# A change to a kernel

A Trainium2 kernel in raw Bass for eight cores. Each change is traced through the code before it is run; then its result is given, and at the end why.

## The inputs

From the reference program:

~~~python
D_MODEL = 1024
BATCH = 1
SEQ = 1024
DEPTH = 1
CTX_LEN = 256
GRID_W = 64
MLA_HEADS = 16
QK_NOPE = 64
QK_ROPE = 32
V_DIM = 64
Q_LORA = 256
KV_LORA = 128
ROPE_PAIRS = QK_ROPE // 4
ROPE_BASE = 10000.0
Q_BLOCK = 128
ATTN_SCALE = (QK_NOPE + QK_ROPE) ** -0.5
D_INNER = 2 * D_MODEL
SSM_HEAD_DIM = 64
SSM_HEADS = D_INNER // SSM_HEAD_DIM
SSM_GROUPS = 8
D_STATE = 128
D_CONV = 5
CHUNK = 128
CONV_DIM = D_INNER + 2 * SSM_GROUPS * D_STATE
D_FF = 4 * D_MODEL
N_MOD = 6
EPS = 1e-6
IN_SPLITS = (Q_LORA, KV_LORA, QK_ROPE, D_INNER, CONV_DIM, 2 * SSM_HEADS, D_MODEL, D_MODEL)
D_IN_PROJ = Q_LORA + KV_LORA + QK_ROPE + D_INNER + CONV_DIM + 2 * SSM_HEADS + 2 * D_MODEL
kernel_name = "hybrid_mla_ssd_dit_block"
~~~

The reference program's inputs, by name, type and shape, before any split over the cores:

~~~text
x: float32 [1, 1024, 1024]
c: float32 [1, 1024]
ctx: float32 [1, 256, 1024]
c_ctx: float32 [1024]
norm1_g: float32 [1, 1024]
norm2_g: float32 [1, 1024]
w_mod: float32 [1, 1024, 6144]
b_mod: float32 [1, 6144]
w_in: float32 [1, 1024, 8672]
q_a_g: float32 [1, 256]
w_uq: float32 [1, 256, 1536]
kv_a_g: float32 [1, 128]
w_ukv: float32 [1, 128, 2048]
qk_q_g: float32 [1, 96]
qk_k_g: float32 [1, 96]
conv_w: float32 [1, 5, 4096]
conv_b: float32 [1, 4096]
dt_bias: float32 [1, 2, 32]
a_log: float32 [1, 2, 32]
d_skip: float32 [1, 2, 32]
ssm_norm_g: float32 [1, 2048]
w_proj_a: float32 [1, 1024, 1024]
w_proj_b: float32 [1, 2048, 1024]
w_out: float32 [1, 1024, 1024]
w_mlp1: float32 [1, 1024, 4096]
w_mlp2: float32 [1, 4096, 1024]
~~~

## The kernel

This version passes the check below. Parts that the changes do not touch are left out, as marked.

~~~python
from contextlib import ExitStack
import numpy as np
import concourse.bass as bass
from concourse import mybir
F32 = mybir.dt.float32
F32R = mybir.dt.float32r
ALU = mybir.AluOpType
ACT = mybir.ActivationFunctionType
AX_X = mybir.AxisListType.X
CORES = 8
P = 128
D = 1024
KD = D // P
NLAT, NCTX = 1024, 256
NTOK = NLAT + NCTX
LT, CT = NLAT // P, NCTX // P
NT = LT + CT
OWN = CT
# ... lines 19 to 24 stand in the diff
QL, KVL = 256, 128
DI = 2 * D
SH, GROUPS, DS = 32, 8, 128
R = SH // GROUPS
HP = DI // SH
GC = DI // GROUPS
TAPS = 5
PAD = TAPS // 2
# ... lines 33 to 40 left out
COL_C = COL_B + GROUPS * DS
COL_DT = COL_C + GROUPS * DS
COL_GA = COL_DT + 2 * SH
# ... lines 44 to 47 left out
K_IDENT, K_MASKS, K_EDGE, K_SCAN = 0, P, 5 * P, 5 * P + 2 * NT * PAD
K_ALL = K_SCAN + NT * 2
def bcast(ap, *shape):
    return ap.to_broadcast([ap.shape[0], *shape])
class Chain:
    def __init__(self, eng, sem):
        self.eng, self.sem, self.n = eng, sem, 0
# ... lines 55 to 65 left out
    def sem(self, name):
        return self.nc.alloc_semaphore(name=name)
def root(pool, step, out, squares, width, minus_half):
    step(pool.tensor_scalar(squares, squares, 1.0 / width, EPS, ALU.mult, ALU.add))
    return pool.tensor_tensor(out, squares, minus_half[:, 0:out.shape[-1]], ALU.pow)
def split(eng, lo, raw, hi):
    return eng.tensor_tensor(lo, raw, hi, ALU.subtract)
# ... lines 73 to 76 left out
RANGES = tuple((t, t + 2) for t in range(0, NT, 2))
# ... lines 78 to 81 left out
def norm_in(k, block, keep, hH, hL, hown, load_more, raw, raw_in):
# ... lines 83 to 85 left out
    with ExitStack() as st:
        sb = lambda n, s, dt=F32: k.sb(st, n, s, dt)
        sem = lambda n: k.sem("n_" + n)
# ... lines 89 to 100 left out
        ps = k.banks(st, "ps_norm")
# ... lines 102 to 131 left out
        def _(pe):
# ... lines 133 to 151 left out
            def turn_rows(b):
                pe.wait_ge(row_ok, b + 1)
                if b == 0:
                    pe.wait_ge(sel_ok, 1)
                for c in range(4):
                    j = 4 * b + c
                    ins = pe.matmul(ps[:, 2, 2 * j:2 * j + 2], mrow[:, b % 2, c * P:(c + 1) * P], sel[:], start=True, stop=True)
                ins.then_inc(mod_turned, 1)
# ... lines 160 to 186 left out
        def _(dve):
# ... lines 188 to 190 left out
            dve.tensor_reduce(sel[:], ident.rearrange("p (j s) -> p s j", j=P // QUAD)[:, 0:2], AX_X, ALU.add).then_inc(sel_ok, 1)
# ... lines 192 to 209 left out
            dve.tensor_tensor(s, s, bcast(n1[:].unsqueeze(2), KD, 2), ALU.mult).then_inc(mod_ok, 1)
# ... lines 211 to 245 left out
        def rounded(act, r):
# ... lines 247 to 250 left out
            if r == own:
                act.activation(hown[:, :, PAD:PAD + P], h[:, :, OWN % 2 * P:(OWN % 2 + 1) * P], ACT.Copy).then_inc(own_ok, 1)
            if r == after:
                c0 = (OWN + 1) % 2 * P
                act.activation(hown[:, :, PAD + P:], h[:, :, c0:c0 + PAD], ACT.Copy).then_inc(own_ok, 1)
            if r == before:
                act.activation(hown[:, :, 0:PAD], h[:, :, 2 * P - PAD:], ACT.Copy).then_inc(own_ok, 1)
            act.activation(hH[:, :, columns(r)], h, ACT.Copy).then_inc(hi_ok, 1)
# ... lines 259 to 276 left out
XW_RING = 4
# ... lines 278 to 281 left out
SEG_ALL = TURN_ALL = (0, 1, 2)
# ... lines 283 to 298 left out
def ssd_params(k, st):
    sb = lambda n, s: k.sb(st, n, s)
    return ([sb(n, [P, 2 * SH]) for n in ("bias", "nega")]
            + [sb("skip2", [P, 2, SH]), sb("conv", [P, GROUPS, 4, TAPS + 1]), sb("gains", [P, GROUPS, 2]), sb("gT", [P, 3]), sb("gr", [P, ROPE])])
# ... lines 303 to 309 left out
def ssd(k, block, norm, params, par_in, keep, hH, hL, hown, cqT, ckvT, kr, uT, raw, raw_in, wH, wL):
    nc, io, last = k.nc, k.io, Handed()
# ... lines 312 to 316 left out
    scan = const[:, K_SCAN:K_ALL]
    N = NT * 2 * SH
    with ExitStack() as st:
        sb = lambda n, s, dt=F32: k.sb(st, n, s, dt)
        sem = lambda n: k.sem("s_" + n)
        xw = sb("xw", [P, XW_RING, 2 * GC])
        tk = sb("tk", [P, NT, GC + DS])
        wc = sb("wc", [P, KD, P])
        ones = sb("ones", [P, P])
        skip = sb("skip", [P, SH])
        W = sb("W", [P, NT, 2, SH])
        DT, EA = (sb(n, [P, 2, SH]) for n in ("DT", "EA"))
        DA = [sb(n, [P, 2, SH], F32R) for n in ("DAH", "DAL")]
# ... lines 330 to 334 left out
        H = sb("H", [P, 2 * GC])
        EC = sb("EC", [P, R * P])
        both = sb("both", [P, 2, R * P])
        sr = [sb(n, [P, 2, R * P], F32R) for n in ("srH", "srL")]
        cbm = ones
        xo = sb("xo_s", [P, GC])
        t1 = sb("t1", [P, 2, GC])
        xd = sb("xd", [P, GC])
        zs = sb("zs", [P, 2, GC])
        u = sb("u", [P, GC])
        ss = sb("ss_s", [P, 3, 2 * NT + 1])
        ssu = sb("ss_u", [P, 3])
        ps = k.banks(st, "ps_ssd")
        v, m, e, l, u_t, dA = (tk[:].rearrange("p t n -> p (t n)")[:, j * N:(j + 1) * N] for j in range(6))
        cs = xw[:].rearrange("p s n -> p (s n)")[:, 0:NT * KV_W].rearrange("p (t n) -> p t n", t=NT)
        cq = xw[:].rearrange("p s n -> p (s n)")[:, NT * KV_W:NT * KV_W + QL]
# ... lines 351 to 353 left out
        junk = t1[:, 0]
        wc_in, rope_in, hi_ok, lo_ok, first_used = sem("wc_in"), sem("rope_in"), sem("hi_ok"), sem("lo_ok"), sem("first_used")
        ring_mm, ring_ev, dt_ev = sem("ring_mm"), sem("ring_ev"), sem("dt_ev")
        turn_mm, turn_ev = sem("turn_mm"), sem("turn_ev")
# ... lines 358 to 364 stand in the diff
        chain_v, chain_a, chain_p = sem("chain_v"), sem("chain_a"), sem("chain_p")
        h = (hH, hL)
        w = (wH, wL)
        def piece(i, k_rows):
            return [t[:, i % FRONT_SPLIT].rearrange("p (k n) -> p k n", k=k_rows) for t in w]
        def wait_piece_used(eng, i):
            if i == 0:
                eng.wait_ge(first_used, 1)
            elif i < SMALL_ITEMS:
                eng.wait_ge(ring_mm, NT)
            elif i < SMALL_ITEMS + CQ_ITEMS:
# ... lines 376 to 379 left out
                    eng.wait_ge(ring_mm, job_of(g, j, len(SEGS) - 1) + 1)
                else:
                    eng.wait_ge(z_mm, g + 1)
        def per_head(ap, n=R):
# ... lines 384 to 389 stand in the diff
        def _(sp):
            def load(i):
                sp.wait_ge(lo_ok, i - FRONT_RAW + 1)
                sp.dma_start(raw[:, i % FRONT_RAW], io["w_front"][i]).then_inc(raw_in[i % FRONT_RAW], 16)
            for i in range(FRONT_RAW, SMALL_ITEMS + CQ_ITEMS):
                load(i)
            for g in range(GROUPS):
# ... lines 397 to 406 left out
        def _(pe):
# ... lines 408 to 425 left out
            def small():
                last = len(RANGES) - 1
                for r, (t0, t1) in enumerate(RANGES):
# ... lines 429 to 431 left out
                    for t in (t0, t1 - 1):
                        ring(t)
                        if r < last or t == t0:
                            for a, b in SMALL_PARTS[:2]:
                                small_part(t, a, b)
                        if t == t0 and r < last:
                            norm.turn_pair(r + 1)
                    norm.wait_split(pe, r)
                    if r < last:
# ... lines 441 to 459 left out
            def stream(g, ct, segs=SEG_ALL):
                i = item_of(g, ("xs0", "xs1", "B")[ct])
                pe.wait_ge(lo_ok, i + 1)
                wp = piece(i, KD)
                for seg in segs:
                    tok, width = SEGS[seg]
                    o = ring(job_of(g, ct, seg))
                    for kk in range(KD):
                        for a, b in PARTS:
                            ins = pe.matmul(o[:, 0:width], wp[a][:, kk], h[b][:, kk, tok:tok + width],
                                            start=kk == 0 and (a, b) == PARTS[0], stop=kk == KD - 1 and (a, b) == PARTS[-1])
                    ins.then_inc(ring_mm, 1)
# ... lines 472 to 477 left out
            def z_own(g):
                if g >= 1:
                    pe.wait_ge(z_ev, g)
                    pe.wait_ge(cbm_ok, g)
                for half, what in enumerate(("z0", "z1")):
# ... lines 483 to 485 left out
                    for kk in range(KD // 2):
                        k_all = half * KD // 2 + kk
                        for a, b in PARTS:
                            ins = pe.matmul(ps[:, 3, 0:GC], h[a][:, k_all, OWN * P:(OWN + 1) * P], wp[b][:, kk],
# ... lines 490 to 500 left out
            def decays():
# ... lines 502 to 504 left out
                for d, (end, own) in enumerate(((SLOW, UP), (SUP, LOW))):
                    pe.matmul(ps[:, 6 + d, 0:NT * SH], masks[:, end], three(dA)[:, :, d], start=True, stop=False)
                    pe.matmul(ps[:, 6 + d, 0:NT * SH], ones[:], three(u_t)[:, :, d], start=False, stop=True)
                    pe.matmul(ps[:, 6 + d, NT * SH:(NT + 1) * SH], masks[:, own], three(dA)[:, OWN, d], start=True, stop=True).then_inc(dec_mm, 1)
            def turn_rows(g, ct, cuts=TURN_ALL):
                what = ("xs0", "xs1", "B")[ct]
                pe.wait_ge(xb_ok, 4 * g + ct + 1)
                row = cv[:, (3 * g + ct) % 2]
                for j in cuts:
                    t0, t1_ = TURN_CUTS[j]
                    o = turn_bank(what, g, j)
                    for t in range(t0, t1_):
                        ins = pe.transpose(o[:, (t - t0) * P:(t - t0 + 1) * P], row[:, t * P:(t + 1) * P], ident)
                    ins.then_inc(turn_mm, 1)
            def state(g, begin=0, end=len(STATE_TILES)):
                if g >= 1 and begin == 0:
                    pe.wait_ge(t1_ok, g)
                for n in range(begin, end):
                    t = STATE_TILES[n]
                    if n == 0 or t in (TURN_CUTS[1][0], TURN_CUTS[2][0]):
# ... lines 525 to 547 stand in the diff
            def own_y(g):
                pe.wait_ge(ec_ok, g + 1)
                pe.wait_ge(xo_ok, g + 1)
                for r in range(R):
                    ins = pe.matmul(ps[:, 7, r * P:(r + 1) * P], EC[:, r * P:(r + 1) * P], xo[:, r // 2 * P:(r // 2 + 1) * P], start=True, stop=True)
                ins.then_inc(y_mm, 1)
            def turn_u(g):
# ... lines 555 to 561 left out
            for g in range(GROUPS):
                stream(g, 0, (0, 1))
                if g >= 2:
                    turn_u(g - 2)
                if g >= 1:
                    turn_rows(g - 1, 2, (0, 1))
                stream(g, 0, (2,))
                if g >= 1:
                    turn_rows(g - 1, 2, (2,))
                    state(g - 1, 0, STATE_FIRST)
                stream(g, 1, (0,))
                if g >= 1:
                    state(g - 1, STATE_FIRST)
                stream(g, 1, (1, 2))
# ... lines 576 to 586 stand in the diff
                    z_own(g)
                c_own(g)
                if g >= 1:
                    own_y(g - 1)
                turn_rows(g, 1, (0, 1))
# ... lines 592 to 598 stand in the diff
            def hi(i):
                act.wait_ge(raw_in[i % FRONT_RAW], 16 * (i // FRONT_RAW + 1))
                if i >= FRONT_SPLIT:
                    wait_piece_used(act, i - FRONT_SPLIT)
                act.activation(wH[:, i % FRONT_SPLIT], raw[:, i % FRONT_RAW], ACT.Copy).then_inc(hi_ok, 1)
            def rows_in(g, ct, segs=SEG_ALL):
                for seg in segs:
# ... lines 606 to 610 left out
                    act.activation(pre[:, tok // P:(tok + width) // P, PAD:PAD + P],
                                   ps[:, n % 3, 0:width].rearrange("p (t n) -> p t n", n=P), ACT.Copy).then_inc(ring_ev, 1)
            def c_in(g):
                n = job_of(g, 3)
                act.wait_ge(ring_mm, n + 1)
                if g >= 1:
# ... lines 617 to 626 stand in the diff
                act.activation(row, row, ACT.Silu).then_inc(xb_ok, 1)
            def turned(*job):
                n = TURN[job]
                act.wait_ge(turn_mm, n + 1)
                return ps[:, 4 + n % 2]
            def rows_turned(g, ct, cuts=TURN_ALL):
                what = ("xs0", "xs1", "B")[ct]
                if g == 0 and ct == 0:
                    act.wait_ge(tab_ok, 1)
                if g >= 1 and ct == 0:
                    act.wait_ge(xd_ok, g)
                if g >= 1 and ct == 2:
                    act.wait_ge(st_mm, len(STATE_TILES) * g)
                for j in cuts:
                    t0, t1_ = TURN_CUTS[j]
                    o = turned(what, g, j)
                    act.activation(tk[:, t0:t1_, ct * P:(ct + 1) * P], o[:, 0:(t1_ - t0) * P].rearrange("p (t n) -> p t n", n=P),
                                   ACT.Copy).then_inc(turn_ev, 1)
# ... lines 645 to 650 left out
            def compressed_norm():
                step(act.activation(junk, cq, ACT.Square, accum_out=ss[:, 0, 2 * NT:]))
                for cols, width in ((slice(0, NT), KVL), (slice(NT, 2 * NT), ROPE), (slice(2 * NT, 2 * NT + 1), QL)):
                    step(act.activation(ss[:, 1, cols], ss[:, 0, cols], ACT.Ln, bias=eps[:], scale=1.0 / width))
                act.activation(ss[:, 2], ss[:, 1], ACT.Exp, scale=-0.5).then_inc(rs_c, 1)
            def compressed_out():
                for j in range(3):
                    o = turned("ckv", 0, j)
                    n_kv = min(4, NT - 4 * j)
                    ins = act.activation(ckvT[:, 4 * j * P:(4 * j + n_kv) * P], o[:, 0:n_kv * P], ACT.Copy, scale=gT[:, 2:3])
                    for c in range(4 - n_kv):
                        ins = act.activation(cqT[:, c], o[:, (n_kv + c) * P:(n_kv + c + 1) * P], ACT.Copy, scale=gT[:, c:c + 1])
                    ins.then_inc(turn_ev, 1)
            def tables():
                for d in range(2):
                    act.wait_ge(dec_mm, d + 1)
                    act.activation(W[:, :, d], ps[:, 6 + d, 0:NT * SH].rearrange("p (c h) -> p c h", c=NT), ACT.Exp)
                    act.activation(EA[:, d], ps[:, 6 + d, NT * SH:(NT + 1) * SH], ACT.Exp).then_inc(act_ok, 1)
            def own_decay(g):
                act.wait_ge(seg_mm, g + 1)
                if g >= 1:
                    act.wait_ge(y_mm, g)
                act.activation(EC[:], ps[:, 7], ACT.Exp).then_inc(e_ok, 1)
# ... lines 674 to 678 left out
            def u_out(g):
                o = turned("u", g, 0)
                for c in range(2):
                    ins = act.activation(uT[:, 2 * g + c], o[:, c * P:(c + 1) * P], ACT.Copy, scale=gains[:, g, c:c + 1])
                ins.then_inc(turn_ev, 1)
            def z_in(g):
# ... lines 685 to 687 left out
                act.activation(zs[:, g % 2], ps[:, 3, 0:GC], ACT.Silu).then_inc(z_ev, 1)
# ... lines 689 to 711 left out
            act.activation(cq, ps[:, JOB_CQ % 3, 0:QL], ACT.Copy).then_inc(ring_ev, 1)
# ... lines 713 to 719 left out
            for g in range(GROUPS):
# ... lines 721 to 734 left out
                    compressed_out()
                silu(g, 0)
                rows_in(g, 1)
# ... lines 738 to 748 stand in the diff
                    hi(item_of(g + 1, "xs0"))
                c_in(g)
                rows_turned(g, 1, (0, 1))
                z_in(g)
                rows_turned(g, 1, (2,))
                if g + 1 < GROUPS:
# ... lines 755 to 760 left out
            last.rows_turned, last.own_decay, last.own_norm, last.u_out, last.state_out = rows_turned, own_decay, own_norm, u_out, state_out
        @block.vector
        def _(dve):
            step = Chain(dve, chain_v)
            four = lambda a: a.rearrange("p (c d h) -> p c d h", c=NT, d=2)
            def small_out(t):
# ... lines 767 to 769 left out
                dve.tensor_tensor(v[:, t * 2 * SH:(t + 1) * 2 * SH], o[:, KV_W:KV_W + 2 * SH], bias[:], ALU.add).then_inc(dt_ev, 1)
            def tables_first():
# ... lines 772 to 779 left out
                dve.tensor_tensor(skip[:], skip2[:, 0], skip2[:, 1], ALU.add)
                dve.wait_ge(act_ok, 2)
                step(dve.tensor_scalar(u_t, e, 1.0, -1.0, ALU.add, ALU.add))
                step(dve.tensor_scalar(v, u_t, 0.0, None, ALU.is_equal))
                step(dve.tensor_tensor(u_t, u_t, v, ALU.add))
                step(dve.reciprocal(u_t, u_t))
                dve.wait_ge(act_ok, 3)
                step(dve.tensor_tensor(l, l, v, ALU.add))
                step(dve.tensor_tensor(l, l, e, ALU.mult))
                step(dve.tensor_tensor(l, l, u_t, ALU.mult))
                step(dve.tensor_tensor(m, l, m, ALU.add))
                step(dve.tensor_tensor(dA.rearrange("p (c h) -> p c h", c=NT), m.rearrange("p (c h) -> p c h", c=NT),
                                       bcast(nega[:].unsqueeze(1), NT, 2 * SH), ALU.mult))
                step(dve.tensor_tensor(per_head(e, 2 * NT), per_head(dA, 2 * NT), bcast(scan.unsqueeze(2), 2 * NT, SH), ALU.mult))
                step(dve.memset(u_t, 0.0))
                total, over = four(e), four(u_t)
                fwd = [t for t in reversed(STATE_TILES)]
                bwd = [t for t in STATE_TILES if t > OWN] + [0, 1]
                for n in range(1, len(STATE_TILES)):
                    for d, order in enumerate((fwd, bwd)):
                        ins = dve.tensor_tensor(over[:, order[n], d], over[:, order[n - 1], d], total[:, order[n - 1], d], ALU.add)
# ... lines 801 to 804 left out
            def compressed_scale():
                dve.wait_ge(rs_c, 1)
                dve.tensor_tensor(cs[:, :, 0:KVL], cs[:, :, 0:KVL], bcast(ss[:, 2, 0:NT].unsqueeze(2), NT, KVL), ALU.mult)
                dve.tensor_scalar(cq, cq, ss[:, 2, 2 * NT:], None, ALU.mult).then_inc(sc_ok, 1)
                step(dve.tensor_tensor(kr[:], cs[:, :, KVL:], bcast(ss[:, 2, NT:2 * NT].unsqueeze(2), NT, ROPE), ALU.mult))
                step(dve.tensor_tensor(kr[:], kr[:], bcast(gr[:].unsqueeze(1), NT, ROPE), ALU.mult))
# ... lines 811 to 813 left out
                for hf in range(2):
                    step(dve.tensor_tensor(halves(kb)[:, :, hf], halves(kr[:, CT:])[:, :, 1 - hf], halves(rope[:, 1])[:, :, hf], ALU.mult))
                step(dve.tensor_tensor(kr[:, CT:], ka, kb, ALU.add))
            def tables_last():
# ... lines 818 to 824 stand in the diff
                    if g >= 1:
                        dve.wait_ge(yo_mm, g)
                    out, tap_at = cvC[:], lambda j: preC[:, j:j + P]
                else:
# ... lines 829 to 835 left out
                cw = conv[:, g, ct]
                step(dve.tensor_scalar(out, tap_at(0), cw[:, 0:1], cw[:, TAPS:TAPS + 1], ALU.mult, ALU.add))
                for tap in range(1, TAPS):
                    ins = dve.scalar_tensor_tensor(out, tap_at(tap), cw[:, tap:tap + 1], out, ALU.mult, ALU.add)
# ... lines 840 to 845 stand in the diff
                    dve.wait_ge(ec_ok, g)
                dve.tensor_copy(cbm[:], ps[:, 3, GC:GC + P]).then_inc(cbm_ok, 1)
            def own_coefficients(g):
                dve.wait_ge(cbm_ok, g + 1)
                dve.wait_ge(e_ok, g + 1)
                dve.wait_ge(mix_ok, g + 1)
                step(dve.tensor_tensor(EC[:], EC[:], both[:, 0], ALU.mult))
                dve.tensor_tensor(per_head(EC[:]), per_head(EC[:]), bcast(cbm[:].unsqueeze(1), R, P), ALU.mult).then_inc(ec_ok, 1)
# ... lines 854 to 856 left out
                for d in range(2):
                    ins = dve.tensor_tensor(per_head(t1[:, d]), per_head(ps[:, 6, d * GC:(d + 1) * GC]),
                                            bcast(EA[:, d, g * R:(g + 1) * R].unsqueeze(2), R, HP), ALU.mult)
                ins.then_inc(t1_ok, 1)
            def own_gated(g):
# ... lines 862 to 866 left out
                dve.tensor_tensor(quads(u[:]), y_cols(ps[:, 7]), quads(xd[:]), ALU.add).then_inc(y_read, 1)
                dve.wait_ge(y_read, g + 1)
                dve.wait_ge(z_ev, g + 1)
                dve.tensor_tensor(u[:], u[:], zs[:, g % 2], ALU.mult).then_inc(u_ok, 1)
            def own_scaled(g):
# ... lines 872 to 887 left out
            dve.memset(pre[:, 0, 0:PAD], 0.0)
            dve.memset(pre[:, 1, PAD + P:], 0.0).then_inc(pads, 1)
            tables_first()
            compressed_scale()
# ... lines 892 to 902 stand in the diff
                    own_gated(g - 1)
# ... lines 904 to 910 stand in the diff
            def lo(i):
                pool.wait_ge(hi_ok, i + 1)
                split(pool, wL[:, i % FRONT_SPLIT], raw[:, i % FRONT_RAW], wH[:, i % FRONT_SPLIT]).then_inc(lo_ok, 1)
            def halos(g, ct):
# ... lines 915 to 917 left out
                last, first, n = slice(P, P + PAD), slice(PAD, 2 * PAD), NT - 1
                pool.tensor_tensor(pre[:, CT + 1:, 0:PAD], pre[:, CT:n, last], edge[:, 0, CT + 1:], ALU.mult)
                pool.tensor_tensor(pre[:, CT, 0:PAD], pre[:, n, last], edge[:, 0, CT], ALU.mult)
                pool.tensor_tensor(pre[:, 1, 0:PAD], pre[:, 0, last], edge[:, 0, 1], ALU.mult)
# ... lines 922 to 928 left out
            def weighted(g):
                for j in range(3):
                    pool.wait_ge(turn_ev, TURN["xs1", g, j] + 1)
                pool.wait_ge(tab_ok, 1)
                for n, t in enumerate(STATE_TILES):
# ... lines 934 to 940 stand in the diff
                    ins.then_inc(xw_ok, 1)
            def own_x(g):
                if g >= 1:
                    pool.wait_ge(y_mm, g)
                own = per_head(tk[:, OWN, 0:GC])
                pool.tensor_copy(xo[:], tk[:, OWN, 0:GC]).then_inc(xo_ok, 1)
                if g >= 1:
                    pool.wait_ge(y_read, g)
                pool.tensor_tensor(per_head(xd[:]), own, bcast(skip[:, g * R:(g + 1) * R].unsqueeze(2), R, HP), ALU.mult).then_inc(xd_ok, 1)
            def mixed(g):
                if g >= 1:
                    pool.wait_ge(ec_ok, g)
                for d in range(2):
                    ins = pool.tensor_tensor(per_head(both[:, d]), bcast(DT[:, d, g * R:(g + 1) * R].unsqueeze(2), R, P),
                                             bcast(masks[:, (UP, LOW)[d]].unsqueeze(1), R, P), ALU.mult)
                step(ins)
                pool.tensor_tensor(both[:, 0], both[:, 0], both[:, 1], ALU.add).then_inc(mix_ok, 1)
            def masked(g):
                if g >= 1:
                    pool.wait_ge(seg_mm, g)
                for part in range(2):
                    for d in range(2):
                        ins = pool.tensor_tensor(per_head(sr[part][:, d]), bcast(DA[part][:, d, g * R:(g + 1) * R].unsqueeze(2), R, P),
                                                 bcast(masks[:, (UP, LOW)[d]].unsqueeze(1), R, P), ALU.mult)
                ins.then_inc(sr_ok, 1)
            def own_sum(g):
                pool.wait_ge(t1_ok, g + 1)
                pool.wait_ge(xd_ok, g + 1)
                step(pool.tensor_tensor(xd[:], xd[:], t1[:, 0], ALU.add))
                pool.tensor_tensor(xd[:], xd[:], t1[:, 1], ALU.add).then_inc(s2_ok, 1)
            def own_root(g):
                pool.wait_ge(usq_ok, g + 1)
                root(pool, step, ssu[:, 1:2], ssu[:, 0:1], GC, keep["minus_half"]).then_inc(rs_ok, 1)
            lo(0)
            lo(1)
            for r in range(1, len(RANGES)):
                norm.root_pair(r)
            for i in range(SMALL_ITEMS, SMALL_ITEMS + CQ_ITEMS + 3):
                lo(i)
            for g in range(GROUPS):
# ... lines 981 to 986 left out
                lo(item_of(g, "z0"))
# ... lines 988 to 991 left out
                lo(item_of(g, "z1"))
# ... lines 993 to 1002 left out
        def wait_streams(eng):
            eng.wait_ge(z_mm, GROUPS)
        def wait_ring(eng):
            eng.wait_ge(ring_ev, job_of(GROUPS - 1, 3) + 1 - NT)
        def wait_over(eng):
            eng.wait_ge(turn_ev, TURN["u", GROUPS - 1, 0] + 1)
        def wait_own_x(eng):
            eng.wait_ge(xd_ok, GROUPS)
        last.wait_own_x = wait_own_x
        last.wait_streams, last.wait_ring, last.wait_over = wait_streams, wait_ring, wait_over
# ... lines 1013 to 1025 left out
def pair_jobs(p):
    ahead = [("proj", p + AHEAD, j) for j in range(NT // 2)] if p + AHEAD < PAIRS else [None] * (NT // 2)
    turns = [("turn", p + 1, h, j) for h in range(2) for j in range(3)] if p + 1 < PAIRS else [None] * 6
# ... lines 1029 to 1047 left out
def attention(k, block, mixer, keep, cqT, ckvT, kr, attT, modrows, tail_raw, tail_in):
# ... lines 1049 to 1051 left out
    with ExitStack() as st:
        sb = lambda n, s, dt=F32: k.sb(st, n, s, dt)
        sem = lambda n: k.sem("a_" + n)
# ... lines 1055 to 1074 left out
        ps = k.banks(st, "ps_a")
# ... lines 1076 to 1111 left out
        def _(sp):
            mixer.wait_streams(sp)
# ... lines 1114 to 1118 left out
            mixer.wait_over(sp)
# ... lines 1120 to 1129 left out
        def _(pe):
# ... lines 1131 to 1203 left out
            g = GROUPS - 1
            mixer.wait_ring(pe)
            q_proj(0)
            q_proj(1)
            mixer.own_decays(g)
            mixer.turn_rows(g, 2)
            mixer.state(g, 0, STATE_FIRST)
            q_proj(2)
            mixer.state(g, STATE_FIRST)
            mixer.turn_u(g - 1)
# ... lines 1214 to 1219 stand in the diff
            mixer.own_y(g)
            pe.wait_ge(q_ok, 1)
            for j in range(HEADS // 4):
# ... lines 1223 to 1226 left out
            mixer.turn_u(g)
            for j in range(NT // 2):
                if j == 3:
                    mixer.wait_over(pe)
# ... lines 1231 to 1253 left out
        def projected(eng, copy, p, j, sem_ev):
            o = taken(eng, "proj", p, j).rearrange("p (t n) -> p t n", t=2)
            tiles = slice(2 * j, 2 * j + 2)
# ... lines 1257 to 1263 left out
        def _(act):
            step = Chain(act, chain_a)
            g = GROUPS - 1
            mixer.wait_streams(act)
            def q_out(j):
                act.activation(qv[:, j * 512:(j + 1) * 512], taken(act, "q", j), ACT.Copy).then_inc(ev_a, 1)
            q_out(0)
            q_out(1)
            mixer.rows_turned(g, 2)
            mixer.own_decay(g)
            act.activation(ckv[0][:], ckvT[:], ACT.Copy).then_inc(hi_ok, 1)
            act.wait_ge(wkv_in, 16)
            act.activation(wkv[0][:].rearrange("p a n -> p (a n)"), wkv_raw, ACT.Copy).then_inc(hi_ok, 1)
# ... lines 1277 to 1299 left out
            def q_turned(j):
                o = taken(act, "qturn", j)
                act.activation(QT[0:QKD, 4 * j:4 * j + 4], o[0:QKD].rearrange("p (h n) -> p h n", h=4), ACT.Copy, scale=gT[0:QKD, 0:1]).then_inc(ev_a, 1)
            def key_turned(p, h, j):
                o = taken(act, "turn", p, h, j)
                t0, t1 = SCORE_CUTS[j]
                act.activation(KT[0:QKD, p % 2, h, t0 * P:t1 * P], o[0:QKD, 0:(t1 - t0) * P], ACT.Copy, scale=gT[0:QKD, 1:2]).then_inc(ev_a, 1)
# ... lines 1307 to 1313 left out
            def late_product(n, i):
# ... lines 1315 to 1318 left out
                act.activation(prod[:, i], late[:, x % LATE_RING, 0], ACT.Copy, scale=act_c[:, 2 * i, 0:1]).then_inc(prod_ok, 1)
# ... lines 1320 to 1365 left out
        def _(dve):
            step = Chain(dve, chain_v)
            g = GROUPS - 1
            mixer.wait_streams(dve)
# ... lines 1370 to 1377 left out
            def q_reduce():
# ... lines 1379 to 1381 left out
                dve.tensor_reduce(ssq[:, 0, HEADS:], rows2[:, :, NOPE:], AX_X, ALU.add).then_inc(qred_ok, 1)
            rows = qv.rearrange("p (h x) -> p h x", h=HEADS)
            rot = rows[:, :, NOPE:]
            def q_scale_rotated():
                dve.wait_ge(qrs_ok, 1)
                dve.wait_ge(par_in, 48)
                step(dve.tensor_tensor(rot, rot, bcast(ssq[:, 0, HEADS:].unsqueeze(2), HEADS, ROPE), ALU.mult))
                step(dve.tensor_tensor(rot, rot, bcast(gr[:].unsqueeze(1), HEADS, ROPE), ALU.mult))
            def q_scale():
                dve.tensor_tensor(qa, rot, bcast(rope[:, 0].unsqueeze(1), HEADS, ROPE), ALU.mult)
                halves = lambda a: a.rearrange("p h (x e y) -> p h x e y", x=2, e=2)
                table = rope[:, 1].rearrange("p (x e y) -> p x e y", x=2, e=2)
                for x in range(2):
                    for e in range(2):
                        ins = dve.tensor_tensor(halves(qb)[:, :, x, e], halves(rot)[:, :, x, 1 - e], bcast(table[:, x, e].unsqueeze(1), HEADS, ROPE // 4), ALU.mult)
                step(ins)
                dve.tensor_tensor(rows[:, :, 0:NOPE], rows[:, :, 0:NOPE], bcast(ssq[:, 0, 0:HEADS].unsqueeze(2), HEADS, NOPE), ALU.mult)
                dve.tensor_tensor(rot, qa, qb, ALU.add).then_inc(q_ok, 1)
                dve.wait_ge(q_ok, 1)
            def key_reduce(p):
# ... lines 1402 to 1404 left out
                dve.tensor_reduce(ssk[:, 0], sq[:].rearrange("p (n x) -> p n x", x=NOPE), AX_X, ALU.add).then_inc(red_ok, 1)
# ... lines 1406 to 1423 left out
            def late_product(n, i):
                x = LATE_ITEMS * n + i
                dve.wait_ge(prod_ok, x + 1)
                dve.scalar_tensor_tensor(prod[:, i], late[:, x % LATE_RING, 1], act_c[:, 2 * i + 1, 0:1], prod[:, i], ALU.mult, ALU.add).then_inc(both_ok, 1)
            def late_row(n):
# ... lines 1429 to 1431 left out
                dve.tensor_tensor(modrows[:, n], o, modrows[:, n], ALU.add).then_inc(ev_v, 1)
# ... lines 1433 to 1439 left out
                    if AEMPTY[AJOB[(name, *which)]][0] == "v":
                        mine[name](*which)
            q_reduce()
# ... lines 1443 to 1448 stand in the diff
            key_reduce(1)
            mixer.own_gated(g)
            dve.wait_ge(lo_v, 1)
            dve.memset(vst[:, :, :, 1].rearrange("p s t x -> p (s t) x"), 1.0).then_inc(one_ok, 1)
            mixer.own_scaled(g)
            mixer.wait_own_x(dve)
# ... lines 1455 to 1460 left out
            mixer.wait_over(dve)
# ... lines 1462 to 1490 left out
        def _(pool):
            g = GROUPS - 1
            step = Chain(pool, chain_p)
            mixer.masked(g)
            mixer.mixed(g)
            mixer.own_root(g - 1)
            mixer.weighted(g)
            mixer.own_x(g)
# ... lines 1499 to 1507 left out
            def key_scale(p):
# ... lines 1509 to 1511 left out
                pool.tensor_tensor(kst[:].rearrange("p t h x -> p (t h) x")[:, :, 0:NOPE], kn[:, p % KN_RING].rearrange("p t h x -> p (t h) x"),
                                   bcast(ssk[:, 1].unsqueeze(2), 2 * NT, NOPE), ALU.mult).then_inc(kst_ok, 1)
            def late_part(n):
                if n >= 1:
                    pool.wait_ge(job_mm, AJOB["late", n - 1] + 1)
                for i in range(1, LATE_ITEMS):
# ... lines 1518 to 1520 left out
                    pool.tensor_tensor(part, prod[:, 0] if i == 1 else part, prod[:, i], ALU.add).then_inc(part_ok, 1)
            pool.wait_ge(qred_ok, 1)
            mixer.wait_own_x(pool)
# ... lines 1524 to 1569 left out
def tail(k, block, mixer, att, keep, hown, uT, attT, modrows, raw_kept, raw_in):
# ... lines 1571 to 1573 left out
    with ExitStack() as st:
        sb = lambda n, s, dt=F32: k.sb(st, n, s, dt)
        sem = lambda n: k.sem("e_" + n)
# ... lines 1577 to 1591 left out
        ps = k.banks(st, "ps_e")
# ... lines 1593 to 1613 left out
        def _(sp):
# ... lines 1615 to 1622 left out
            for half in range(HALVES):
                cols = slice(half * 512, half * 512 + 512)
                sp.wait_ge(out_ok, half + 1)
                sp.dma_start(io["out"][:, cols], x1[:, cols]).then_inc(stored, 16)
# ... lines 1627 to 1706 left out
        def _(act):
            next_hi = 0
            def hi_to(upto):
                nonlocal next_hi
                while next_hi < min(upto, len(TAIL)):
# ... lines 1712 to 1715 left out
                    act.activation(w[:, n % TAIL_SPLIT, 0], raw(n), ACT.Copy).then_inc(hi_ok, 1)
# ... lines 1717 to 1719 left out
            def turned_hi(n, dst, bank):
                act.wait_ge(turned, n + 1)
                act.activation(dst, ps[:, bank].rearrange("p (j n) -> p j n", n=P), ACT.Copy).then_inc(thi, 1)
            def first_hi(x):
# ... lines 1724 to 1727 left out
                if x == 0:
                    att.wait_keys_used(act)
                    act.activation(ho[0][:], hown[:, :, PAD:PAD + P], ACT.Copy).then_inc(st_hi, 1)
# ... lines 1731 to 1736 left out
            mixer.wait_over(act)
            act.activation(at[0][:], attT[:], ACT.Copy).then_inc(st_hi, 1)
            for g, name in enumerate(("ga", "gb")):
                for half in range(HALVES):
# ... lines 1741 to 1743 left out
                    if (name, half) == ("ga", 1):
                        act.activation(uu[0][:], uT[:], ACT.Copy).then_inc(st_hi, 1)
# ... lines 1746 to 1773 left out
        def _(dve):
# ... lines 1775 to 1802 left out
            for half in range(HALVES):
# ... lines 1804 to 1806 left out
                cols = slice(half * 512, half * 512 + 512)
# ... lines 1808 to 1813 left out
            for half in range(HALVES):
                lo_before("wb", half, 7)
                done(dve, "wb", half, 7)
                cols = slice(half * 512, half * 512 + 512)
                step(dve.tensor_tensor(sig[:, 2 + half], ps[:, 6 + half], sig[:, 2 + half], ALU.mult))
                dve.tensor_tensor(mg[:, cols], mg[:, cols], sig[:, 2 + half], ALU.add).then_inc(mg_ok, 1)
# ... lines 1820 to 1824 left out
            for half in range(HALVES):
                lo_before("wo", 0, 3) if half == 0 else lo_to(TAIL["wo", 1, 3] + NORM_AHEAD)
                done(dve, "wo", half, 3)
                cols = slice(half * 512, half * 512 + 512)
                step(dve.tensor_tensor(x1[:, cols], ps[:, 2 + half], gate1[:, cols], ALU.mult))
                dve.tensor_tensor(x1[:, cols], x1[:, cols], xo[:, cols], ALU.add).then_inc(x1_ok, 1)
            for half in range(HALVES):
                cols = slice(half * 512, half * 512 + 512)
# ... lines 1833 to 1835 left out
            for half in range(HALVES):
                cols = slice(half * 512, half * 512 + 512)
                dve.scalar_tensor_tensor(mg[:, cols], mg[:, cols], ss[:, 2:3], shift2[:, cols], ALU.mult, ALU.add).then_inc(xn_ok, 1)
# ... lines 1839 to 1855 left out
            for half in range(HALVES):
                cols = slice(half * 512, half * 512 + 512)
                step(dve.tensor_tensor(mg[:, cols], ps[:, 4 + half], gate2[:, cols], ALU.mult))
                dve.tensor_tensor(x1[:, cols], x1[:, cols], mg[:, cols], ALU.add).then_inc(out_ok, 1)
# ... lines 1860 to 1865 left out
def build(nc, io):
    k = Ctx(nc, io)
    with ExitStack() as top:
# ... lines 1869 to 1875 left out
        with nc.Block() as block:
            with ExitStack() as st:
# ... lines 1878 to 1882 left out
                mixer = ssd(k, block, norm, params, params_in, keep, hH, hL, hown, cqT, ckvT, kr, uT, raw, raw_in, wH, wL)
# ... lines 1884 to 1891 left out
def _constants(core):
# ... lines 1893 to 1898 left out
    scan = np.zeros((NT, 2), np.float32)
# ... lines 1900 to 1904 left out
    flat = np.concatenate([edge.ravel(), scan.ravel()])
# ... lines 1906 to 1973 left out
def program(inputs, nc):
# ... lines 1975 to 1977 left out
    io = {n[3:]: nc.dram_tensor(n, a.shape, F32, kind="ExternalInput").ap() for n, a in maps[0].items()}
    io["out"] = nc.dram_tensor("out_0", (P, D), F32, kind="ExternalOutput").ap()
# ... lines 1980 to 1990 left out
~~~

## The check

Each version is built for the chip and then run in the instruction-level simulator with its race detector on. The run must end, and the outputs must be finite and agree with the reference within bounds. A version can fail by a data race, a semaphore race, a deadlock, NaN or inf, wrong values, a read of memory that it has not written, or a refusal by the build. The simulator fills memory that was never written with NaN and refuses most reads of bytes that still belong to an earlier tile. The race detector takes semaphore waits and drains, with what follows from them, as order. Queue order serves between TensorE's matmuls and transposes, except in the row-tile case below; on another engine it does not order a compute instruction's write after an earlier compute instruction's read, whatever the distance. It also counts as data races, when nothing orders them, two engines on one PSUM bank and 32-partition quadrant, reads included; two matmuls from different row tiles of one tiling mode into one bank and quadrant; and two Pool instructions in which different Q7 cores both read or both write the same 16 partitions, the cores being counted from each operand's start partition. A wait on an engine's compute instruction covers its earlier compute instructions. Most reads of SBUF or PSUM bytes last written under another tensor's name are refused, padding included.

## Change 1, to the kernel above

~~~diff
--- before.py
+++ after.py
@@ -19,6 +19,8 @@
 MIRRORED = CORES // 2
 BACK_ONLY = tuple(range(OWN + 1, OWN + 1 + CORES // 2))
 STATE_TILES = tuple(t for t in range(NT) if t != OWN)
+ONE_WAY = tuple(t for t in STATE_TILES if t > BACK_ONLY[-1])
+BOTH_WAYS = len(STATE_TILES) - len(ONE_WAY)
 HEADS, NOPE, ROPE, VD = 16, 64, 32, 64
 QKD = NOPE + ROPE
 PAIRS = HEADS // 2
@@ -358,7 +360,7 @@
         dve_ok, act_ok, dec_mm, tab_ok, rs_c, sc_ok, ones_ok = (
             sem(n) for n in ("dve_ok", "act_ok", "dec_mm", "tab_ok", "rs_c", "sc_ok", "ones_ok"))
         halo_ok, conv_ok, xb_ok = sem("halo_ok"), sem("conv_ok"), sem("xb_ok")
-        xw_ok, st_mm, xd_ok, xo_ok, mix_ok, sr_ok, h_ok = (sem(n) for n in ("xw_ok", "st_mm", "xd_ok", "xo_ok", "mix_ok", "sr_ok", "h_ok"))
+        xw_ok, st_mm, h_read, xd_ok, xo_ok, mix_ok, sr_ok, h_ok = (sem(n) for n in ("xw_ok", "st_mm", "h_read", "xd_ok", "xo_ok", "mix_ok", "sr_ok", "h_ok"))
         seg_mm, e_ok, cb_mm, cbm_ok, ec_ok = (sem(n) for n in ("seg_mm", "e_ok", "cb_mm", "cbm_ok", "ec_ok"))
         yo_mm, t1_ok, s2_ok, y_mm, y_read, u_ok = (sem(n) for n in ("yo_mm", "t1_ok", "s2_ok", "y_mm", "y_read", "u_ok"))
         usq_ok, rs_ok, un_ok, z_mm, z_ev, pads = sem("usq_ok"), sem("rs_ok"), sem("un_ok"), sem("z_mm"), sem("z_ev"), sem("pads")
@@ -384,6 +386,9 @@
             return ap.rearrange("p (r x) -> p r x", r=n)
         def y_cols(ap):
             return ap.rearrange("p (a q x) -> p a q x", a=R // 2, x=HP)[:, :, 0:4:3]
+        def one_way(t):
+            j = ONE_WAY.index(t)
+            return ps[:, 3, 0:GC] if j == 0 else ps[:, 7, (j - 1) * GC:j * GC]
         def group_heads(tab, g):
             return tab[:, :, g * R:(g + 1) * R]
         @block.sync
@@ -525,23 +530,36 @@
                         j = [a <= t < b for a, b in TURN_CUTS].index(True)
                         pe.wait_ge(turn_ev, TURN["B", g, j] + 1)
                     pe.wait_ge(xw_ok, len(STATE_TILES) * g + n + 1)
-                    lo = GC if t in BACK_ONLY else 0
-                    pe.matmul(ps[:, 6, lo:2 * GC], tk[:, t, GC:], xw[:, (len(STATE_TILES) * g + n) % XW_RING, lo:],
-                              start=n == 0, stop=n == len(STATE_TILES) - 1).then_inc(st_mm, 1)
+                    x = xw[:, (len(STATE_TILES) * g + n) % XW_RING]
+                    if t in ONE_WAY:
+                        if t == ONE_WAY[0]:
+                            pe.wait_ge(z_ev, g + 1)
+                        if t == ONE_WAY[1]:
+                            if g == GROUPS - 1:
+                                pe.wait_ge(e_ok, g + 1)
+                            elif g >= 1:
+                                pe.wait_ge(y_read, g)
+                        pe.matmul(one_way(t), tk[:, t, GC:], x[:, GC:], start=True, stop=True).then_inc(st_mm, 1)
+                    else:
+                        lo = GC if t in BACK_ONLY else 0
+                        pe.matmul(ps[:, 6, lo:2 * GC], tk[:, t, GC:], x[:, lo:], start=n == 0, stop=n == BOTH_WAYS - 1).then_inc(st_mm, 1)
             def own_decays(g):
                 pe.wait_ge(sr_ok, g + 1)
                 if g >= 1:
                     pe.wait_ge(y_read, g)
+                if g < GROUPS - 1:
+                    pe.wait_ge(h_ok, g + 1)
                 for part in range(2):
                     for d in range(2):
                         ins = pe.matmul(ps[:, 7], ends[:, d], sr[part][:, d], start=part == d == 0, stop=part == d == 1)
                 ins.then_inc(seg_mm, 1)
-            def own_states(g):
+            def own_products(g):
                 pe.wait_ge(xb_ok, 4 * g + 4)
+                pe.wait_ge(h_ok, g + 1)
                 if g >= 1:
                     pe.wait_ge(cbm_ok, g)
                 pe.matmul(ps[:, 3, GC:GC + P], cv[:, (3 * g + 2) % 2, OWN * P:(OWN + 1) * P], cvC[:], start=True, stop=True).then_inc(cb_mm, 1)
-                pe.wait_ge(h_ok, g + 1)
+            def own_states(g):
                 for d in range(2):
                     ins = pe.matmul(ps[:, 6, d * GC:(d + 1) * GC], cvC[:], H[:, d * GC:(d + 1) * GC], start=True, stop=True)
                 ins.then_inc(yo_mm, 1)
@@ -576,11 +594,13 @@
                 if g == 0:
                     turn_compressed()
                     decays()
+                turn_rows(g, 0, (0, 1))
+                if g >= 1:
+                    own_products(g - 1)
+                stream(g, 2, (0,))
                 if g >= 1:
                     own_decays(g - 1)
                     own_states(g - 1)
-                turn_rows(g, 0, (0, 1))
-                stream(g, 2, (0,))
                 turn_rows(g, 0, (2,))
                 stream(g, 2, (1, 2))
                 if g == GROUPS - 1:
@@ -592,7 +612,7 @@
                 if g < GROUPS - 1:
                     z_own(g)
                 turn_rows(g, 1, (2,))
-            last.turn_rows, last.state, last.own_decays, last.own_states, last.own_y, last.turn_u = turn_rows, state, own_decays, own_states, own_y, turn_u
+            last.turn_rows, last.state, last.own_decays, last.own_products, last.own_states, last.own_y, last.turn_u = turn_rows, state, own_decays, own_products, own_states, own_y, turn_u
         @block.scalar
         def _(act):
             step = Chain(act, chain_a)
@@ -617,10 +637,10 @@
                     act.wait_ge(conv_ok, 4 * g)
                 act.activation(preC[:], ps[:, n % 3, 0:TPAD], ACT.Copy).then_inc(ring_ev, 1)
             def state_out(g):
-                act.wait_ge(st_mm, len(STATE_TILES) * (g + 1))
+                act.wait_ge(st_mm, len(STATE_TILES) * g + BOTH_WAYS)
                 if g >= 1:
                     act.wait_ge(yo_mm, g)
-                act.activation(H[:], ps[:, 6], ACT.Copy).then_inc(h_ok, 1)
+                act.activation(H[:], ps[:, 6], ACT.Copy).then_inc(h_read, 1)
             def silu(g, ct):
                 act.wait_ge(conv_ok, 4 * g + ct + 1)
                 row = cv[:, (3 * g + ct) % 2] if ct < 3 else cvC[:]
@@ -738,11 +758,11 @@
                 hi(item_of(g, "z1"))
                 if g == 0:
                     tables()
-                if g >= 1:
-                    own_decay(g - 1)
                 rows_turned(g, 0, (0, 1))
                 silu(g, 1)
                 rows_in(g, 2, (0,))
+                if g >= 1:
+                    own_decay(g - 1)
                 rows_turned(g, 0, (2,))
                 rows_in(g, 2, (1, 2))
                 if g + 1 < GROUPS:
@@ -818,7 +838,9 @@
                 dve.wait_ge(act_ok, 5)
                 flat = W[:].rearrange("p c d h -> p (c d h)")
                 step(dve.tensor_tensor(flat, flat, m, ALU.mult))
-                dve.tensor_tensor(per_head(flat, 2 * NT), per_head(flat, 2 * NT), bcast(scan.unsqueeze(2), 2 * NT, SH), ALU.mult).then_inc(tab_ok, 1)
+                step(dve.tensor_tensor(per_head(flat, 2 * NT), per_head(flat, 2 * NT), bcast(scan.unsqueeze(2), 2 * NT, SH), ALU.mult))
+                turns = slice(ONE_WAY[0], ONE_WAY[-1] + 1)
+                dve.tensor_tensor(W[:, turns, 1], W[:, turns, 1], W[:, turns, 0], ALU.add).then_inc(tab_ok, 1)
             def convolve(g, ct):
                 dve.wait_ge(halo_ok, 4 * g + ct + 1)
                 if ct == 3:
@@ -840,6 +862,16 @@
                     if tap < TAPS - 1:
                         step(ins)
                 ins.then_inc(conv_ok, 1)
+            def states_summed(g):
+                dve.wait_ge(st_mm, len(STATE_TILES) * (g + 1))
+                dve.wait_ge(h_read, g + 1)
+                for t in ONE_WAY:
+                    for d in range(2):
+                        cols = slice(d * GC, (d + 1) * GC)
+                        ins = dve.scalar_tensor_tensor(H[:, cols], one_way(t), scan[:, 2 * t + d:2 * t + d + 1], H[:, cols], ALU.mult, ALU.add)
+                    if t != ONE_WAY[-1]:
+                        step(ins)
+                ins.then_inc(h_ok, 1)
             def own_masked(g):
                 dve.wait_ge(cb_mm, g + 1)
                 if g >= 1:
@@ -892,11 +924,12 @@
             for g in range(GROUPS):
                 convolve(g, 0)
                 if g >= 1:
-                    own_masked(g - 1)
+                    states_summed(g - 1)
                 else:
                     tables_last()
                 convolve(g, 1)
                 if g >= 1:
+                    own_masked(g - 1)
                     own_coefficients(g - 1)
                 convolve(g, 2)
                 if g >= 1:
@@ -904,7 +937,7 @@
                 convolve(g, 3)
                 if g >= 1:
                     own_scaled(g - 1)
-            last.own_masked, last.own_coefficients, last.own_gated, last.own_scaled = own_masked, own_coefficients, own_gated, own_scaled
+            last.states_summed, last.own_masked, last.own_coefficients, last.own_gated, last.own_scaled = states_summed, own_masked, own_coefficients, own_gated, own_scaled
         @block.gpsimd
         def _(pool):
             step = Chain(pool, chain_p)
@@ -934,7 +967,7 @@
                     x = len(STATE_TILES) * g + n
                     if x >= XW_RING:
                         pool.wait_ge(st_mm, x - XW_RING + 1)
-                    d0 = 1 if t in BACK_ONLY else 0
+                    d0 = 1 if t in BACK_ONLY + ONE_WAY else 0
                     for d in range(d0, 2):
                         ins = pool.tensor_tensor(per_head(xw[:, x % XW_RING, d * GC:(d + 1) * GC]), per_head(tk[:, t, 0:GC]),
                                                  bcast(W[:, t, d, g * R:(g + 1) * R].unsqueeze(2), R, HP), ALU.mult)
@@ -1214,6 +1247,7 @@
             pe.wait_ge(lo_v, 1)
             for j in range(NT // 2):
                 proj(0, j)
+            mixer.own_products(g)
             mixer.own_states(g)
             for j in range(NT // 2):
                 proj(1, j)
@@ -1443,6 +1477,7 @@
             empty([("proj", 0, j) for j in range(NT // 2)])
             q_scale_rotated()
             key_reduce(0)
+            mixer.states_summed(g)
             mixer.own_masked(g)
             mixer.own_coefficients(g)
             q_scale()
~~~

### Trace

1. The hunks, in order.
- Constants: `ONE_WAY`, `BOTH_WAYS`.
- Semaphore `h_read` added.
- `one_way(t)`: bank 3 columns 0:GC, or a half of bank 7.
- PE `state`: late tiles go to banks 3 and 7, with waits on `z_ev`, `e_ok`, `y_read`; `own_decays` waits `h_ok`; `own_products` is split from `own_states`.
- PE loop: `own_products(g-1)` precedes `stream(g, 2, (0,))`; decays and states follow it.
- ACT: `state_out` waits for fewer matmuls and increments `h_read`; `own_decay` moves later.
- DVE: `tables_last` sums W; new `states_summed`; `own_masked` moves behind `convolve(g, 1)`.
- Pool: late tiles weight only d=1.
- Attention: `own_products` and `states_summed` are called for g=7.

2. Constants. NT=10 and OWN=2, so `BACK_ONLY`=(3,4,5,6), `STATE_TILES`=(0,1,3,4,5,6,7,8,9), `ONE_WAY`=(7,8,9), `BOTH_WAYS`=6. GC=256. The targets are bank 3 [0:256], bank 7 [0:256] and bank 7 [256:512]. Each matmul fits one bank.

3. Arithmetic. Are the two directions separable after `W[:, turns, 1]` becomes their sum? W was already multiplied by `scan`. A non-own latent tile lies on one side of the own tile, so one entry is zero. The old scheme's full product per direction equals scan[t,d] times the summed-weight product, if `scan` is 0/1. Its fill is left out, but it is a mask in `tables_first` and `tables_last`. The index `2*t+d` matches `np.zeros((NT, 2))` ravelled. The added `step` orders the in-place sum after the masking.

4. Pool halves. For tile 7, `d0`=1, so only `xw[..., GC:]` is written, and PE reads only `x[:, GC:]`. No stale half is read. `xw_ok` still increments once per tile, nine per group.

5. Bank 6. Tile 0 starts across 512 columns, tile 1 adds, and tiles 3 to 6 add to 256:512. Stop comes at n=5, on the upper half only. Does the lower half suffer for lack of stop? The Trainium skill's PSUM page says `last_mm` has no observable effect on hardware and that hardware allows a synchronised partial read. `state_out` waits `st_mm` at 9g+6, the last bank 6 matmul. Later matmuls hit banks 3 and 7, so ACT may read bank 6 meanwhile.

6. Bank 3 before tile 7. `z_own(g)` wrote it and ACT read it in `z_in(g)`; `pe.wait_ge(z_ev, g + 1)` covers that read. DVE's `cbm` read of group g-1 is covered because `z_own(g)` waited `cbm_ok` at g. Afterwards `own_products(g)` waits `h_ok` g+1, which follows DVE's read of tile 7. The next `z_own` waits `cbm_ok`, later still on DVE.

7. Bank 7 before tile 8.
- g=0: the earlier content is from `decays`. ACT reads it in `tables`; `act_ok` 5, `tab_ok`, `xw_ok` lead to PE.
- g=1..6: `y_read` >= g, from `own_gated(g-1)`, covers the last reader.
- g=7: `own_decays(7)` runs before `state(7)`, and `e_ok` 8 covers ACT's EC read.
Tile 9's start clears bits, not tile 8's data, per the PSUM page. For g<7 `own_decays` waits `h_ok` g+1. For g=7 the next writer is `own_y(7)`, which waits `ec_ok` 8, after `states_summed(7)` on DVE.

8. H. ACT writes it after `yo_mm` g, so after PE's read, which followed `h_ok` and thus DVE's previous writes. DVE then waits `h_read` g+1 and `st_mm` 9(g+1). The two d halves are disjoint, and `step` separates tiles. Each `scalar_tensor_tensor` has one PSUM tensor, one SBUF tensor and an SBUF `[P, 1]` scalar, so the single-PSUM-input rule holds and the starts share quadrant 0.

9. Deadlock in the loop, g=1. PE: `state(0)` needs `z_ev` 1, issued by ACT in trip 0. DVE: `convolve(1,0)`, then `states_summed(0)` needs `st_mm` 9 and `h_read` 1. PE's `own_products(0)` needs `h_ok` 1 and `xb_ok` 4. Could PE's `y_read` wait at tile 8 choke Pool? At that point `st_mm` is 9g+7 and `weighted(g)` needs at most 9g+5, so Pool gets past it. ACT's `own_decay` sits after `rows_in(g, 2, (0,))`, matching PE's order. The ACT place of `state_out` is left out; the old PE wait on `h_ok` before `turn_rows(g, 0)` already demanded it ahead of `rows_turned(g, 0)`. A middle trip g=4 has the same chain.

10. Attention. ACT: `rows_turned(7, 2)`, then `own_decay(7)`. PE gives both sources, `own_decays(7)` and `turn_rows(7, 2)`, before it can need `e_ok` 8. PE then waits for `h_ok` 8 at `own_products(7)`. DVE reaches `states_summed(7)` after emptying proj 0, `q_scale_rotated` and `key_reduce(0)`. Those need q and proj 0 results, issued on PE before. No cycle shows. The banks of the proj jobs are left out; bank 3 now carries tile 7 across `proj(0, j)`, which cannot be checked from printed lines.

11. The moved `own_masked`. `own_products(g-1)` reads `cv[:, (3*(g-1)+2) % 2]`. For g=1 that is slot 0, and `convolve(1, 1)` concerns slot (3+1)%2=0. For g=7 it is slot 0 again (20%2 and 22%2). The old DVE order put `own_masked(g-1)`, with `wait_ge(cb_mm, g)`, ahead of this convolve. Now `states_summed` comes ahead, and its waits (`st_mm`, `h_read`) do not follow the `cb_mm` matmul. Is the write still ordered after the read? `halo_ok` descends from `stream(g, 1)`, which is earlier on PE, so it gives nothing. The answer lies in the non-C branch of `convolve`, whose lines before `cw` are left out; they hold the buffer-reuse waits. Whether they include `cb_mm` is not printed. If they do, no deadlock follows, since `own_products(g-1)` needs only counts already given, `h_ok` among them.

12. `cvC`: `own_products` and `own_states` both read it before `yo_mm`, and `convolve(g, 3)` waits `yo_mm` g. `silu` of C follows that. This closes.

13. Weighing. No printed line yields a certain fault. The main open risk is a data race on `cv` between the B·C matmul and `convolve(g, 1)`; next is bank 3 in attention. The riskiest new PSUM accesses, DVE's reads of banks 3 and 7, are closed by the `h_ok` waits in `own_products` and `own_decays`. The forecast is that it passes, with a data race as the alternative.

Verdict before the run: it passes the check (chance of passing: 66 in 100).

### Result

The version passed the check. It also gave the right result on a Trainium2 chip.

## Why change 1 passed

A near version failed with a data race:

~~~text
PsumBankConflict: PSUM bank conflict (core 0): DVE READ(ps_ssd) and the earlier PE WRITE(ps_ssd) both use PSUM bank 3, partitions 0-31, and nothing orders them: the earlier instruction is PE instruction #842 and engine DVE is only synchronized with PE instructions through #793.
Prior Instruction I-1201 :  PE Matmult wait:S[s_xb_ok]>=4 out=[dt.float32@ps_ssd_set+1792:[[4096, 128], [1, 128]]] in=[dt.float32@cvC_set:[[128, 128], [1, 128]], dt.float32@cv_set+256:[[2560, 128], [1, 128]]] start_tensor_calc=True stop_tensor_calc=True tile_size=(128, 128) tile_position=(0, 0)  update:S[s_cb_mm]++1
[cut]
~~~

From that version to this one:

~~~diff
--- before.py
+++ after.py
@@ -556,9 +556,9 @@
             def own_products(g):
                 pe.wait_ge(xb_ok, 4 * g + 4)
+                pe.wait_ge(h_ok, g + 1)
                 if g >= 1:
                     pe.wait_ge(cbm_ok, g)
                 pe.matmul(ps[:, 3, GC:GC + P], cv[:, (3 * g + 2) % 2, OWN * P:(OWN + 1) * P], cvC[:], start=True, stop=True).then_inc(cb_mm, 1)
             def own_states(g):
-                pe.wait_ge(h_ok, g + 1)
                 for d in range(2):
                     ins = pe.matmul(ps[:, 6, d * GC:(d + 1) * GC], cvC[:], H[:, d * GC:(d + 1) * GC], start=True, stop=True)
@@ -595,7 +595,7 @@
                     turn_compressed()
                     decays()
+                turn_rows(g, 0, (0, 1))
                 if g >= 1:
                     own_products(g - 1)
-                turn_rows(g, 0, (0, 1))
                 stream(g, 2, (0,))
                 if g >= 1:
@@ -926,9 +926,9 @@
                 if g >= 1:
                     states_summed(g - 1)
-                    own_masked(g - 1)
                 else:
                     tables_last()
                 convolve(g, 1)
                 if g >= 1:
+                    own_masked(g - 1)
                     own_coefficients(g - 1)
                 convolve(g, 2)
~~~

The change puts tile 7's state product in bank 3, `ps[:, 3, 0:GC]`, and DVE reads it in `states_summed`. The B·C product of `own_products` goes to `ps[:, 3, GC:GC + P]`: other columns, but the same bank and quadrants. The easiest break is therefore PE writing that product while DVE still reads tile 7. The check's rule, and the Trainium skill's PSUM page, make two engines on one bank and quadrant a conflict at any columns.

In this version `pe.wait_ge(h_ok, g + 1)` stands ahead of that matmul, and DVE raises `h_ok` only on the last instruction of `states_summed(g)`.

The near version had that wait in `own_states`, after the product. Its message fits. The writer waits only `S[s_xb_ok]>=4`, so g=0. Its output offset 1792 is 3·512 + 256, bank 3 column 256, and it updates `s_cb_mm`. The DVE reader's own line is cut, but of the printed DVE reads of bank 3 only those of `states_summed(0)` can be meant, since `own_masked(0)` waits for `cb_mm` at 1, which this very write raises. DVE was synchronized with PE only through #793, and the write is #842.

Bank 7 is held likewise: `own_decays` waits `h_ok` for g below 7, and for g=7 `own_y` waits `ec_ok` at 8. Before tile 7 is written, `z_ev` at g+1 covers ACT's read of bank 3.

The trace in hindsight. Step 6 decided it: "Afterwards `own_products(g)` waits `h_ok` g+1, which follows DVE's read of tile 7", the very wait whose absence failed the near version. Steps 10 and 11 left doubts on unprinted lines: bank 3 across `proj(0, j)`, and the `cv` slot reused by `convolve(g, 1)` after `own_masked` moved behind it. The pass shows that the detector found no conflict at either: the two `cv` accesses are therefore ordered, by waits or drains or what follows from them, while for `proj(0, j)` it does not show whether those jobs use bank 3 at all. Step 3's 0/1 `scan` also rested on left-out fill; the matching values in the check and on the chip support it. Step 9 inferred the place of `state_out`, and the run's end settles that there is no deadlock.

To carry over. When a change parks a partial result in free columns of a PSUM bank, find the next instruction of another engine on that bank at any columns, and check that it waits for the last read of the parked result.
